# Hybrid mixer: batching both heads of the short query blocks in the two attention branches, an earlier interleaved projection, and a later hand-back of the weight-split engine

A Trainium2 kernel in Tile, reviewed for correctness before it was run.

## The reference

~~~python
import math, functools
import jax, jax.numpy as jnp
from jax import lax
import numpy as np
D_MODEL = 1024
BATCH = 1
SEQ = 512
DEPTH = 2
A_HEADS = 4
A_QK_DIM = 32
A_V_DIM = 2 * A_QK_DIM
B_HEADS = 4
B_HEAD_DIM = 64
C_HEADS = 4
C_HEAD_DIM = 128
CONV_K = 4
CHUNK = 64
Q_BLOCK = 128
D_FF = 2816
A_WIDTH = A_HEADS * A_V_DIM
B_WIDTH = B_HEADS * B_HEAD_DIM
C_WIDTH = C_HEADS * C_HEAD_DIM
MIX_WIDTH = A_WIDTH + B_WIDTH + C_WIDTH
SPLIT_SIZES = (A_HEADS * 2 * A_QK_DIM, A_HEADS * 2 * A_QK_DIM, A_WIDTH, B_WIDTH, B_WIDTH, B_WIDTH, 3 * C_WIDTH, C_WIDTH, C_HEADS, C_HEADS)
N_IN = sum(SPLIT_SIZES)
DEEPNORM_ALPHA = (2.0 * DEPTH) ** 0.25
DEEPNORM_BETA = (8.0 * DEPTH) ** -0.25
LN_EPS = 1e-5
RMS_EPS = 1e-6
kernel_name = 'hybrid_diff_stick_deltanet_macaron'
def layer_norm(x, g, b):
    xf = x.astype(jnp.float32)
    mu = jnp.mean(xf, axis=-1, keepdims=True)
    var = jnp.mean(jnp.square(xf - mu), axis=-1, keepdims=True)
    return ((xf - mu) * lax.rsqrt(var + LN_EPS) * g.astype(jnp.float32) + b.astype(jnp.float32)).astype(x.dtype)
def rms_norm(x, g):
    xf = x.astype(jnp.float32)
    y = xf * lax.rsqrt(jnp.mean(jnp.square(xf), axis=-1, keepdims=True) + RMS_EPS)
    return (y * g.astype(jnp.float32)).astype(x.dtype)
def l2_normalize(x):
    xf = x.astype(jnp.float32)
    return xf * lax.rsqrt(jnp.sum(jnp.square(xf), axis=-1, keepdims=True) + RMS_EPS)
def swiglu(x, w_gu, w_down):
    gate, up = jnp.split(x @ w_gu, 2, axis=-1)
    return (jax.nn.silu(gate) * up) @ w_down
def sweep_query_blocks(block_fn, q):
    b, h, s, d = q.shape
    nb = s // Q_BLOCK
    q_blocks = jnp.moveaxis(q.reshape(b, h, nb, Q_BLOCK, d), 2, 0)
    starts = jnp.arange(nb, dtype=jnp.int32) * Q_BLOCK
    out = lax.map(lambda qs: block_fn(qs[0], qs[1]), (q_blocks, starts))
    return jnp.moveaxis(out, 0, 2).reshape(b, h, s, out.shape[-1])
def diff_attention_block(q_blk, start, k1, k2, v, lam):
    q1, q2 = jnp.split(q_blk, 2, axis=-1)
    t = start + jnp.arange(Q_BLOCK)
    s = jnp.arange(k1.shape[2])
    causal = s[None, :] <= t[:, None]
    scale = A_QK_DIM ** -0.5
    def probs(qi, ki):
        sc = jnp.einsum('bhqd,bhkd->bhqk', qi, ki).astype(jnp.float32) * scale
        return jax.nn.softmax(jnp.where(causal, sc, -jnp.inf), axis=-1)
    w = probs(q1, k1) - lam * probs(q2, k2)
    return jnp.einsum('bhqk,bhkd->bhqd', w.astype(v.dtype), v)
def stick_breaking_block(q_blk, start, k, v):
    t = start + jnp.arange(Q_BLOCK)
    s = jnp.arange(k.shape[2])
    strict = s[None, :] < t[:, None]
    z = jnp.einsum('bhqd,bhkd->bhqk', q_blk, k).astype(jnp.float32) * (B_HEAD_DIM ** -0.5)
    log_stay = jnp.where(strict, jax.nn.log_sigmoid(-z), 0.0)
    log_tail = lax.cumsum(log_stay, axis=3, reverse=True) - log_stay
    w = jnp.where(strict, jnp.exp(jax.nn.log_sigmoid(z) + log_tail), 0.0)
    return jnp.einsum('bhqk,bhkd->bhqd', w.astype(v.dtype), v)
def causal_depthwise_conv(x, w):
    return lax.conv_general_dilated(x, w[:, None, :].astype(x.dtype), window_strides=(1,), padding=[(w.shape[0] - 1, 0)], dimension_numbers=('NWC', 'WIO', 'NWC'), feature_group_count=x.shape[-1])
def gated_delta_rule(q, k, v, g, beta):
    b, h, s, dk = q.shape
    dv = v.shape[-1]
    n = s // CHUNK
    q = q.astype(jnp.float32) * (dk ** -0.5)
    k = k.astype(jnp.float32)
    v = v.astype(jnp.float32)
    chunks = lambda a: a.reshape(b, h, n, CHUNK, *a.shape[3:])
    q, k, v, g, beta = chunks(q), chunks(k), chunks(v), chunks(g), chunks(beta)
    g = jnp.cumsum(g, axis=-1)
    lower = jnp.tril(jnp.ones((CHUNK, CHUNK), dtype=bool))
    strict = jnp.tril(jnp.ones((CHUNK, CHUNK), dtype=bool), -1)
    gdiff = g[..., :, None] - g[..., None, :]
    decay = jnp.where(lower, jnp.exp(jnp.where(lower, gdiff, 0.0)), 0.0)
    k_beta = k * beta[..., None]
    l_mat = jnp.where(strict, jnp.einsum('bhncd,bhned->bhnce', k_beta, k) * decay, 0.0)
    t_mat = l_mat + jnp.eye(CHUNK, dtype=jnp.float32)
    rhs = jnp.concatenate([v * beta[..., None], k_beta * jnp.exp(g)[..., None]], axis=-1)
    sol = lax.linalg.triangular_solve(t_mat, rhs, left_side=True, lower=True, unit_diagonal=True)
    u, w = sol[..., :dv], sol[..., dv:]
    intra = jnp.where(lower, jnp.einsum('bhncd,bhned->bhnce', q, k) * decay, 0.0)
    def step(state, inp):
        q_i, k_i, u_i, w_i, g_i, a_i = inp
        v_new = u_i - jnp.einsum('bhck,bhkv->bhcv', w_i, state)
        out = jnp.einsum('bhck,bhkv->bhcv', q_i * jnp.exp(g_i)[..., None], state) + jnp.einsum('bhcs,bhsv->bhcv', a_i, v_new)
        g_last = g_i[..., -1:]
        state = state * jnp.exp(g_last)[..., None] + jnp.einsum('bhck,bhcv->bhkv', k_i * jnp.exp(g_last - g_i)[..., None], v_new)
        return state, out
    xs = tuple(jnp.moveaxis(a, 2, 0) for a in (q, k, u, w, g, intra))
    state0 = jnp.zeros((b, h, dk, dv), jnp.float32)
    _, out = lax.scan(step, state0, xs)
    return jnp.moveaxis(out, 0, 2).reshape(b, h, s, dv)
def hybrid_mixer(xn, w_in, conv_w, dn_a_log, dn_dt_bias, dn_norm_g, diff_lambda, diff_norm_g, sb_norm_g, w_out, lambda_init):
    b, s, _ = xn.shape
    points = np.cumsum(SPLIT_SIZES)[:-1].tolist()
    qa, ka, va, qb, kb, vb, qkv_c, z_c, beta_c, a_c = jnp.split(xn @ w_in, points, axis=-1)
    heads = lambda t, nh: t.reshape(b, s, nh, -1).transpose(0, 2, 1, 3)
    tokens = lambda t: t.transpose(0, 2, 1, 3).reshape(b, s, -1)
    k1, k2 = jnp.split(heads(ka, A_HEADS), 2, axis=-1)
    lf = diff_lambda.astype(jnp.float32)
    lam = jnp.exp(jnp.sum(lf[0] * lf[1])) - jnp.exp(jnp.sum(lf[2] * lf[3])) + lambda_init
    oa = sweep_query_blocks(functools.partial(diff_attention_block, k1=k1, k2=k2, v=heads(va, A_HEADS), lam=lam), heads(qa, A_HEADS))
    oa = rms_norm(oa, diff_norm_g) * (1.0 - lambda_init)
    ob = sweep_query_blocks(functools.partial(stick_breaking_block, k=heads(kb, B_HEADS), v=heads(vb, B_HEADS)), heads(qb, B_HEADS))
    ob = rms_norm(ob, sb_norm_g)
    qc, kc, vc = jnp.split(jax.nn.silu(causal_depthwise_conv(qkv_c, conv_w)), 3, axis=-1)
    g = -jnp.exp(dn_a_log.astype(jnp.float32)) * jax.nn.softplus(a_c.astype(jnp.float32) + dn_dt_bias.astype(jnp.float32))
    beta = jax.nn.sigmoid(beta_c.astype(jnp.float32))
    oc = gated_delta_rule(l2_normalize(heads(qc, C_HEADS)), l2_normalize(heads(kc, C_HEADS)), heads(vc, C_HEADS), g.transpose(0, 2, 1), beta.transpose(0, 2, 1))
    oc = rms_norm(oc, dn_norm_g) * jax.nn.silu(heads(z_c, C_HEADS).astype(jnp.float32))
    o = jnp.concatenate([tokens(oa).astype(xn.dtype), tokens(ob).astype(xn.dtype), tokens(oc).astype(xn.dtype)], axis=-1)
    return o @ w_out
def setup_inputs(seed: int = 0) -> dict:
    key = jax.random.key(seed)
    ks = jax.random.split(key, 16)
    f32 = jnp.float32
    x = jax.random.normal(ks[0], (BATCH, SEQ, D_MODEL), f32)
    ffn1_w_gu = jax.random.normal(ks[1], (DEPTH, D_MODEL, 2 * D_FF), f32) * D_MODEL ** -0.5
    ffn1_w_down = jax.random.normal(ks[2], (DEPTH, D_FF, D_MODEL), f32) * (D_FF ** -0.5 * DEEPNORM_BETA)
    ffn2_w_gu = jax.random.normal(ks[3], (DEPTH, D_MODEL, 2 * D_FF), f32) * D_MODEL ** -0.5
    ffn2_w_down = jax.random.normal(ks[4], (DEPTH, D_FF, D_MODEL), f32) * (D_FF ** -0.5 * DEEPNORM_BETA)
    ln_g = 1.0 + 0.02 * jax.random.normal(ks[5], (DEPTH, 3, D_MODEL), f32)
    ln_b = 0.02 * jax.random.normal(ks[6], (DEPTH, 3, D_MODEL), f32)
    w_in = jax.random.normal(ks[7], (DEPTH, D_MODEL, N_IN), f32) * D_MODEL ** -0.5
    conv_w = jax.random.normal(ks[8], (DEPTH, CONV_K, 3 * C_WIDTH), f32) * CONV_K ** -0.5
    dn_a_log = jnp.log(jax.random.uniform(ks[9], (DEPTH, C_HEADS), f32, 1.0, 16.0))
    dt = jnp.exp(jax.random.uniform(ks[10], (DEPTH, C_HEADS), f32, math.log(1e-3), math.log(1e-1)))
    dn_dt_bias = dt + jnp.log(-jnp.expm1(-dt))
    dn_norm_g = 1.0 + 0.02 * jax.random.normal(ks[11], (DEPTH, C_HEAD_DIM), f32)
    diff_lambda = 0.1 * jax.random.normal(ks[12], (DEPTH, 4, A_QK_DIM), f32)
    diff_norm_g = 1.0 + 0.02 * jax.random.normal(ks[13], (DEPTH, A_V_DIM), f32)
    sb_norm_g = 1.0 + 0.02 * jax.random.normal(ks[14], (DEPTH, B_HEAD_DIM), f32)
    w_out = jax.random.normal(ks[15], (DEPTH, MIX_WIDTH, D_MODEL), f32) * (MIX_WIDTH ** -0.5 * DEEPNORM_BETA)
    return {'x': x, 'ffn1_w_gu': ffn1_w_gu, 'ffn1_w_down': ffn1_w_down, 'ffn2_w_gu': ffn2_w_gu, 'ffn2_w_down': ffn2_w_down, 'ln_g': ln_g, 'ln_b': ln_b, 'w_in': w_in, 'conv_w': conv_w, 'dn_a_log': dn_a_log, 'dn_dt_bias': dn_dt_bias, 'dn_norm_g': dn_norm_g, 'diff_lambda': diff_lambda, 'diff_norm_g': diff_norm_g, 'sb_norm_g': sb_norm_g, 'w_out': w_out}
def reference(x, ffn1_w_gu, ffn1_w_down, ffn2_w_gu, ffn2_w_down, ln_g, ln_b, w_in, conv_w, dn_a_log, dn_dt_bias, dn_norm_g, diff_lambda, diff_norm_g, sb_norm_g, w_out):
    for l in range(DEPTH):
        lambda_init = 0.8 - 0.6 * math.exp(-0.3 * l)
        x = layer_norm(DEEPNORM_ALPHA * x + 0.5 * swiglu(x, ffn1_w_gu[l], ffn1_w_down[l]), ln_g[l, 0], ln_b[l, 0])
        mix = hybrid_mixer(x, w_in[l], conv_w[l], dn_a_log[l], dn_dt_bias[l], dn_norm_g[l], diff_lambda[l], diff_norm_g[l], sb_norm_g[l], w_out[l], lambda_init)
        x = layer_norm(DEEPNORM_ALPHA * x + mix, ln_g[l, 1], ln_b[l, 1])
        x = layer_norm(DEEPNORM_ALPHA * x + 0.5 * swiglu(x, ffn2_w_gu[l], ffn2_w_down[l]), ln_g[l, 2], ln_b[l, 2])
    return x
_drawn_inputs = setup_inputs
def setup_inputs(seed=0):
    import zlib
    import numpy as np
    out = dict(_drawn_inputs(seed))
    spreads = {}
    factors = {}
    for name, (base, spread) in spreads.items():
        noise = np.random.default_rng([zlib.crc32(name.encode()), seed]).standard_normal(out[name].shape)
        drawn = base * np.exp(spread * noise) if base else spread * noise
        out[name] = __import__('jax').numpy.asarray(drawn.astype(out[name].dtype))
    for name, factor in factors.items():
        out[name] = (out[name] * factor).astype(out[name].dtype)
    return out
~~~

## The kernel before

This version passed the check below.

Parts that the change does not touch are left out, as marked.

~~~python
import math
from contextlib import ExitStack
import numpy as np
import concourse.bass as bass
import concourse.tile as tile
from concourse import mybir
F32 = mybir.dt.float32
F32R = mybir.dt.float32r
BF16 = mybir.dt.bfloat16
I32 = mybir.dt.int32
AF = mybir.ActivationFunctionType
ALU = mybir.AluOpType
P = 128
T = 512
D = 1024
KD = D // P
FF = 2816
NJ = FF // P
DEPTH = 2
ALPHA = (2.0 * DEPTH) ** 0.25
LN_EPS = 1e-5
RMS_EPS = 1e-6
CH = 8
PC = 4
NF = 4
# ... lines 26 to 28 left out
WS = 6
WX = 5
KQV = 27
HALVES = ((0, 256), (256, 512))
class Ctx:
    pass
class Stream:
# ... lines 36 to 55 left out
    def get(self, b, n=1, eng=None):
# ... lines 57 to 59 left out
        if q not in self.parts:
            c = b // CH
            if c not in self.raw:
                r = g.wr.tile([P, CH * P], F32, name="wraw")
# ... lines 64 to 69 left out
            hi = pool.tile([P, PC * P], F32R, name="whi")
            lo = pool.tile([P, PC * P], F32R, name="wlo")
# ... lines 72 to 86 left out
def rsqrt(g, pool, out, x, n, tag):
    nc = g.nc
    t = pool.tile([P, n], F32, name=f"{tag}_t")
# ... lines 90 to 95 left out
class Norm:
# ... lines 97 to 103 left out
    def residual(self, d, behind=None):
        g = self.g
        xhi, xlo = g.x[d]
        t = g.xp.tile([P, T], F32, name="x")
# ... lines 108 to 111 left out
    def start(self):
        g = self.g
        self.acc1 = g.lnp.tile([P, T], F32, name="lt")
        self.acc2 = g.lnp.tile([P, T], F32, name="lt")
        self.piv = g.lnp.tile([P, T], F32, name="lt")
    def add(self, d, ps, lo, hi):
# ... lines 118 to 121 left out
        if d == 0:
            nc.vector.scalar_tensor_tensor(out=t, in0=t, scalar=self.mul, in1=ps, op0=ALU.mult, op1=ALU.add)
            pp = g.ps.tile([P, T], F32, name="pa")
            near = g.lnp.tile([P, T], F32R, name="lt")
# ... lines 126 to 135 left out
        sq = g.lnp.tile([P, T], F32, name="lt")
# ... lines 137 to 140 left out
    def stats(self, lo, hi):
# ... lines 142 to 144 left out
        st = g.ps.tile([P, T], F32, name="pa")
# ... lines 146 to 149 left out
        m = g.sm.tile([P, 2, n], F32, name="ln_m")
# ... lines 151 to 153 left out
        v = g.sm.tile([P, n], F32, name="ln_v")
        self.yn = yn = g.sm.tile([P, 2, n], F32, name="ln_yn")
# ... lines 156 to 160 left out
    def apply(self, lo, hi, final=False):
# ... lines 162 to 167 left out
        def spread():
            bc.append(g.ps.tile([P, T], F32, name="pa"))
# ... lines 170 to 178 left out
        def feature(d):
# ... lines 180 to 189 left out
            if lo == 0:
                self.new[d] = (g.xp.tile([P, T], F32R, name="x"), g.xp.tile([P, T], F32R, name="x"))
# ... lines 192 to 198 left out
def ffn(g, idx, final, mixes):
    nc = g.nc
    st = g.st
    with g.tc.tile_pool(name="ffn", bufs=NJ, reuse_waits="tile") as fp, \
            g.tc.tile_pool(name="pd", bufs=6, space=bass.MemoryType.PSUM, reuse_waits="tile") as g.pd:
# ... lines 204 to 209 left out
        def post(j, pg, pu):
            sg = g.lnp.tile([P, T], F32, name="lt")
            hhi = fp.tile([P, T], F32R, name="hhi")
            hlo = fp.tile([P, T], F32R, name="hlo")
# ... lines 214 to 225 left out
        def pt(i):
            if tiles[i] is None:
                tiles[i] = g.pd.tile([P, T], F32, name="pd")
# ... lines 229 to 287 left out
def full_tile(g, b, pt):
    for k in range(KD):
        mm3(g, pt, g.st.get(b + k), g.x[k], k == 0, k == KD - 1)
def project_norm(g, nm, ksum, final=False, tail=1, loads=(), head=None, bank=None):
    nm.start()
    def steps(lo, hi, ds):
# ... lines 294 to 309 left out
NEG = -1.0e30
HEADS = 4
NC = T // P
SB = 16
SLAB = (P // SB) * (SB * P + SB)
# ... lines 315 to 325 left out
NMASK = 5
# ... lines 327 to 336 left out
def flat(ap):
    return ap.rearrange("p c t -> p (c t)")
def ch(c):
    return slice(c * P, (c + 1) * P)
def mixer(g, l):
# ... lines 342 to 348 left out
    kp = ctx.enter_context(g.tc.tile_pool(name="mix", bufs=KQV, reuse_waits="tile"))
    mp = early.enter_context(g.tc.tile_pool(name="delta", bufs=2, side="right", reuse_waits="tile"))
    at = early.enter_context(g.tc.tile_pool(name="att", bufs=7, side="right", reuse_waits="tile"))
    g.pd = ctx.enter_context(g.tc.tile_pool(name="pd", bufs=2, space=bass.MemoryType.PSUM, reuse_waits="tile"))
    psc = ctx.enter_context(g.tc.tile_pool(name="psc", bufs=2, space=bass.MemoryType.PSUM, reuse_waits="tile"))
    pav = ctx.enter_context(g.tc.tile_pool(name="pav", bufs=1, space=bass.MemoryType.PSUM, reuse_waits="tile"))
    def pd():
        return g.pd.tile([P, T], F32, name="pd")
    def py():
        return psc.tile([P, T], F32, name="psc")
    def pa():
        return g.ps.tile([P, T], F32, name="pa")
    def px():
        return pa().rearrange("p (c t) -> p c t", t=P)
    def tmp():
        return g.lnp.tile([P, NC, P], F32, name="lt")
    def wide(dt=F32):
        return kp.tile([P, T], dt, name="kqv")
    def small(name, shape=(HEADS, NC)):
        return sm.tile([P] + list(shape), F32, name=name, bufs=1)
    table = lastact = None
    def act(**kw):
        nonlocal lastact
        lastact = nc.scalar.activation(**kw)
# ... lines 373 to 385 left out
    V = []
    qb, kb_, qa, ka = [], [], [], []
    def project_v():
        bv = st.take(4 * KD)
        pv = [pd(), pd()] + [pav.tile([P, T], F32, name="pt"), py()]
# ... lines 391 to 401 left out
    def stack(p, dst, f, w, keys):
# ... lines 403 to 412 left out
        for i in range(n):
# ... lines 414 to 420 left out
            dst.append(ts)
    def project_qk(q, k, sc, b, w):
        for keys, dst, f in ((0, q, sc), (1, k, 1.0)):
            p = pd()
# ... lines 425 to 428 left out
    heads_in = [pd(), pd(), py(), pav.tile([P, T], F32, name="po")]
# ... lines 430 to 440 left out
    p = pav.tile([P, T], F32, name="pt")
# ... lines 442 to 448 left out
    def convolved(h, b):
        for w, dst in enumerate((kT, qT, vT)):
# ... lines 451 to 459 left out
            e = g.lnp.tile([P, T], F32, name="lt")
# ... lines 461 to 474 left out
    def products(h):
        bank = py() if h < 2 else pav.tile([P, T], F32, name=("po", "pt")[h - 2])
# ... lines 477 to 480 left out
        nc.vector.tensor_tensor(out=d, in0=pk, in1=mid(g.ident, NC), op=ALU.mult)
        nc.vector.tensor_reduce(out=xs[:, 0, h], in_=d, axis=mybir.AxisListType.X, op=ALU.add)
        nc.vector.tensor_scalar(out=xs[:, 0, h], in0=xs[:, 0, h], scalar1=RMS_EPS, scalar2=None, op0=ALU.add)
    gb = pa()
    for c in range(NC):
        nc.tensor.transpose(out=gb[:, 2 * n * c:2 * n * (c + 1)], in_=ba[:, ch(c)], identity=g.ident[0:2 * n, 0:2 * n])
    gb = gb[:, 0:2 * n * NC].rearrange("p (c x) -> p x c", x=2 * n)
    gv = small("gv2", (n, NC))
# ... lines 489 to 494 left out
    av = small("gav")
    nc.scalar.activation(out=av, in_=v, func=AF.Abs)
    act(out=av, in_=av, func=AF.Exp, scale=-1.0)
    act(out=av, in_=av, func=AF.Ln, bias=1.0)
    nc.vector.scalar_tensor_tensor(out=v, in0=v, scalar=0.0, in1=av, op0=ALU.max, op1=ALU.add)
    ea = small("gea", (HEADS,))
    act(out=ea, in_=g.alog[:, l], func=AF.Exp)
    nc.vector.scalar_tensor_tensor(out=v, in0=v, scalar=-1.0, in1=last(ea, NC), op0=ALU.mult, op1=ALU.mult)
    act(out=beta, in_=beta, func=AF.Exp)
    nc.vector.tensor_scalar(out=beta, in0=beta, scalar1=1.0, scalar2=None, op0=ALU.add)
    nc.vector.reciprocal(out=beta, in_=beta)
    cum = pa()
    ng = HEADS * NC
    nc.tensor.matmul(out=cum[:, 0:ng], lhsT=g.mask[:, 1], rhs=flat(v), start=True, stop=True)
    nc.tensor.matmul(out=cum[:, ng:2 * ng], lhsT=g.ones, rhs=flat(v), start=True, stop=True)
    G = small("G", (2, HEADS, NC))
    fl = "p w h c -> p (w h c)"
# ... lines 512 to 515 left out
    eG = small("eG", (2, HEADS, NC))
    act(out=eG, in_=G, func=AF.Exp)
    neG = small("neG")
    nc.vector.tensor_scalar(out=neG, in0=eG[:, 0], scalar1=-1.0, scalar2=None, op0=ALU.mult)
    ekd = small("ekd")
    nc.vector.tensor_tensor(out=ekd, in0=Gl, in1=Gc, op=ALU.subtract)
    act(out=ekd, in_=ekd, func=AF.Exp)
    rk = ys[:, 0]
    brk, s1, kds, irk, sq_, sq2 = (small(n) for n in ("brk", "s1", "kds", "irk", "sqs", "sq2"))
    def norms(h0, n):
        hs = slice(h0, h0 + n)
        x = sm.tile([P, 2, n, NC], F32, name="nkx")
        y = sm.tile([P, 2, n, NC], F32, name="nky")
        nc.vector.tensor_copy(out=x, in_=xs[:, :, hs])
        rsqrt(g, sm, y.rearrange(fl), x.rearrange(fl), 2 * n * NC, "nk")
        nc.vector.tensor_copy(out=ys[:, :, hs], in_=y)
        nc.vector.tensor_tensor(out=brk[:, hs], in0=beta[:, hs], in1=rk[:, hs], op=ALU.mult)
        nc.vector.tensor_tensor(out=s1[:, hs], in0=brk[:, hs], in1=rk[:, hs], op=ALU.mult)
        nc.vector.tensor_tensor(out=kds[:, hs], in0=ekd[:, hs], in1=rk[:, hs], op=ALU.mult)
        nc.vector.tensor_tensor(out=irk[:, hs], in0=xs[:, 0, hs], in1=rk[:, hs], op=ALU.mult)
        nc.vector.tensor_scalar(out=sq_[:, hs], in0=ys[:, 1, hs], scalar1=float(P) ** -0.5, scalar2=None, op0=ALU.mult)
        nc.vector.tensor_tensor(out=sq2[:, hs], in0=sq_[:, hs], in1=sq_[:, hs], op=ALU.mult)
    intra, LTs = [None] * HEADS, [None] * HEADS
    def triangle(h):
        pg = px()
        for c in range(NC):
            nc.tensor.transpose(out=pg[:, c], in_=Gc[:, h, c:c + 1].to_broadcast([P, P]), identity=g.ident)
        dt = tmp()
        nc.vector.tensor_tensor(out=dt, in0=pg, in1=mid(g.mask[:, 0], NC), op=ALU.add)
        eg = tmp()
        act(out=eg, in_=pg, func=AF.Exp)
        for c in range(NC):
            act(out=dt[:, c], in_=dt[:, c], func=AF.Exp, bias=negG[:, h, c:c + 1])
        pk = kk[h]
        LT = mp.tile([P, NC, P], F32, name="inv", bufs=10)
# ... lines 551 to 555 left out
        for c in range(NC):
            nc.tensor.matmul(out=pq[:, c], lhsT=kT[h][:, ch(c)], rhs=qT[h][:, ch(c)], start=True, stop=True)
        intra[h] = mp.tile([P, NC, P], F32, name="intra", bufs=4)
        for c in range(NC):
# ... lines 560 to 563 left out
    XT, X = [None] * HEADS, [None] * HEADS
    def base(h0, n):
        q = n * NC * P // SB
        U = mp.tile([q, SB, SB], F32, name="blk")
        nc.sync.dma_start(out=U, in_=diagonals(g.scr[0], h0, n))
        Y = mp.tile([q, SB, SB], F32, name="blk")
        tt = mp.tile([q, SB * SB // 4], F32, name="blkt", bufs=1)
        nc.gpsimd.memset(Y, 0.0)
        nc.gpsimd.memset(Y.rearrange("p i j -> p (i j)")[:, 0:SB * SB:SB + 1], 1.0)
        for k in range(SB - 1, 0, -1):
            w = SB - k
            t = tt[:, 0:k * w].rearrange("p (i j) -> p i j", j=w)
            nc.vector.tensor_tensor(out=t, in0=U[:, 0:k, k:k + 1].to_broadcast([q, k, w]),
                                    in1=Y[:, k:k + 1, k:SB].to_broadcast([q, k, w]), op=ALU.mult)
            nc.vector.tensor_tensor(out=Y[:, 0:k, k:SB], in0=Y[:, 0:k, k:SB], in1=t, op=ALU.subtract)
        nc.sync.dma_start(out=diagonals(g.scr[1], h0, n), in_=Y)
        nc.vector.tensor_copy(out=U, in_=Y.rearrange("p i j -> p j i"))
        nc.sync.dma_start(out=diagonals(g.scr[2], h0, n), in_=U)
        for h in range(h0, h0 + n):
            XT[h] = mp.tile([P, NC, P], F32, name="XT", bufs=4)
            nc.sync.dma_start(out=XT[h], in_=slabs(g.scr[1], h))
            X[h] = mp.tile([P, NC, P], F32, name="inv", bufs=10)
            nc.sync.dma_start(out=X[h], in_=slabs(g.scr[2], h))
    def double(h):
# ... lines 588 to 590 left out
        for c in range(NC):
            nc.tensor.matmul(out=pt[:, c], lhsT=lx[:, c], rhs=X[h][:, c], start=True, stop=True)
        Y = mp.tile([P, NC, P], F32, name="inv", bufs=10)
        nc.scalar.copy(out=Y, in_=pt)
        pt = px()
        for c in range(NC):
            nc.tensor.matmul(out=pt[:, c], lhsT=Y[:, c], rhs=XT[h][:, c], start=True, stop=True)
        nc.vector.tensor_tensor(out=XT[h], in0=XT[h], in1=pt, op=ALU.subtract)
        pt = px()
        for c in range(NC):
            nc.tensor.transpose(out=pt[:, c], in_=XT[h][:, c], identity=g.ident)
        nc.scalar.copy(out=X[h], in_=pt)
    vb, kd = [None] * HEADS, [None] * HEADS
    def join(h, m):
        corners = [(slice(b, b + m), slice(b + m, b + 2 * m)) for b in range(0, P, 2 * m)]
        pt = px()
        for c in range(NC):
            for lo, hi in corners:
                nc.tensor.matmul(out=pt[hi, c, lo], lhsT=LTs[h][lo, c, hi], rhs=X[h][lo, c, lo], start=True, stop=True)
        Y = mp.tile([P, NC, P], F32, name="inv", bufs=10)
        for lo, hi in corners:
            nc.scalar.copy(out=Y[hi, :, lo], in_=pt[hi, :, lo])
        pt = px()
        for c in range(NC):
            for lo, hi in corners:
                nc.tensor.matmul(out=pt[lo, c, hi], lhsT=Y[hi, c, lo], rhs=XT[h][hi, c, hi], start=True, stop=True)
        for lo, hi in corners:
            nc.vector.tensor_tensor(out=XT[h][lo, :, hi], in0=XT[h][lo, :, hi], in1=pt[lo, :, hi], op=ALU.subtract)
        if 2 * m < P:
            n = P // 2
            pt = px()
            for c in range(NC):
                nc.tensor.transpose(out=pt[0:n, c, 0:n], in_=XT[h][0:n, c, 0:n], identity=g.ident[0:n, 0:n])
            nc.scalar.copy(out=X[h][0:n, :, 0:n], in_=pt[0:n, :, 0:n])
    def operands(h):
        pn = px()
        for c in range(NC):
            nc.tensor.transpose(out=pn[:, c], in_=kT[h][:, ch(c)], identity=g.ident)
        kd[h] = mp.tile([P, NC, P], F32, name="inv", bufs=10)
        nc.vector.tensor_tensor(out=kd[h], in0=pn, in1=last(kds[:, h], P), op=ALU.mult)
        pn = px()
        for c in range(NC):
            nc.tensor.transpose(out=pn[:, c], in_=vT[h][:, ch(c)], identity=g.ident)
        vb[h] = mp.tile([P, NC, P], F32, name="inv", bufs=10)
        nc.vector.tensor_tensor(out=vb[h], in0=pn, in1=last(irk[:, h], P), op=ALU.mult)
    def scan(hp, c, S):
        n = len(hp)
        if c:
            pv = pa().rearrange("p (h t) -> p h t", t=P)
            for i, h in enumerate(hp):
                nc.tensor.matmul(out=pv[:, i], lhsT=kT[h][:, ch(c)], rhs=S[:, i], start=True, stop=True)
            for i, h in enumerate(hp):
                nc.vector.scalar_tensor_tensor(out=vb[h][:, c], in0=pv[:, i], scalar=neG[:, h, c:c + 1], in1=vb[h][:, c],
                                               op0=ALU.mult, op1=ALU.add)
        pv = pa().rearrange("p (h t) -> p h t", t=P)
        for i, h in enumerate(hp):
            nc.tensor.matmul(out=pv[:, i], lhsT=XT[h][:, c], rhs=vb[h][:, c], start=True, stop=True)
        vn = mp.tile([P, n, P], F32, name="vn", bufs=4)
        nc.vector.tensor_tensor(out=vn, in0=pv[:, 0:n], in1=last(brk[:, hp[0]:hp[0] + n, c], P), op=ALU.mult)
        Sn = None
        if c < NC - 1:
            ps = pa().rearrange("p (h t) -> p h t", t=P)
            for i, h in enumerate(hp):
                nc.tensor.matmul(out=ps[:, i], lhsT=kd[h][:, c], rhs=vn[:, i], start=True, stop=True)
            Sn = mp.tile([P, n, P], F32, name="S", bufs=4)
            if c == 0:
                nc.vector.tensor_copy(out=Sn, in_=ps[:, 0:n])
            else:
                for i, h in enumerate(hp):
                    nc.vector.scalar_tensor_tensor(out=Sn[:, i], in0=S[:, i], scalar=eG[:, 1, h, c:c + 1], in1=ps[:, i],
                                                   op0=ALU.mult, op1=ALU.add)
        po = pa().rearrange("p (h t) -> p h t", t=P)
        for i, h in enumerate(hp):
            if c:
                nc.tensor.matmul(out=po[:, i], lhsT=qT[h][:, ch(c)], rhs=S[:, i], start=True, stop=False)
            nc.tensor.matmul(out=po[:, i], lhsT=intra[h][:, c], rhs=vn[:, i], start=c == 0, stop=True)
        return Sn, po
    oc = []
    later = []
    def emit(hp, cs, o):
        n = len(hp)
        hs = slice(hp[0], hp[0] + n)
        c2 = slice(cs[0], cs[0] + 2)
        sq = tmp()
        nc.scalar.activation(out=sq, in_=o, func=AF.Square)
        ms = sm.tile([P, n, 2], F32, name="oms")
        f = sm.tile([P, n, 2], F32, name="of")
        msf, ff = (x.rearrange("p h c -> p (h c)") for x in (ms, f))
        nc.vector.tensor_reduce(out=msf, in_=sq, axis=mybir.AxisListType.X, op=ALU.add)
        nc.vector.scalar_tensor_tensor(out=ms, in0=ms, scalar=1.0 / P, in1=sq2[:, hs, c2], op0=ALU.mult, op1=ALU.mult)
        nc.vector.tensor_scalar(out=msf, in0=msf, scalar1=RMS_EPS, scalar2=None, op0=ALU.add)
        rsqrt(g, sm, ff, msf, 2 * n, "orr")
        nc.vector.tensor_tensor(out=f, in0=f, in1=sq_[:, hs, c2], op=ALU.mult)
        nc.vector.tensor_tensor(out=o, in0=o, in1=last(ff, P), op=ALU.mult)
        def turn():
            pt = pa()
            for i in range(2 * n):
                nc.tensor.transpose(out=pt[:, ch(i)], in_=o[:, i], identity=g.ident)
            r = slice(cs[0] * P, (cs[0] + 2) * P)
            for i, h in enumerate(hp):
                nc.scalar.mul(out=oc[h][:, r], in_=pt[:, 2 * i * P:2 * (i + 1) * P], mul=g.dng[:, l:l + 1])
        return turn
    def state(pairs):
        n = len(pairs)
        S, o, turn = [None] * n, [None] * n, [None] * n
        for c in range(NC):
            for i, hp in enumerate(pairs):
                if c % 2 == 0:
                    o[i] = mp.tile([P, 2 * len(hp), P], F32, name="o", bufs=3)
                S[i], po = scan(hp, c, S[i])
                nc.scalar.copy(out=o[i].rearrange("p (h c) t -> p h c t", c=2)[:, :, c % 2], in_=po[:, 0:len(hp)])
                if turn[i]:
                    turn[i]()
                    turn[i] = None
                if c % 2:
                    turn[i] = emit(hp, (c - 1, c), o[i])
        later.extend(turn)
    nm = Norm(g, 3 * l + 1, ALPHA, LN_EPS)
    def triangles():
        for h in range(HEADS):
            products(h)
        norms(0, HEADS)
        for h in range(HEADS):
            triangle(h)
        base(0, HEADS)
    def delta():
        for h in range(HEADS):
            double(h)
        for m in (P // 4, P // 2):
            for h in range(HEADS):
                join(h, m)
    def outputs():
        for h in range(HEADS):
            operands(h)
        oc.extend(g.xp.tile([P, T], F32, name="x") for _ in range(HEADS))
        state(((0, 1), (2, 3)))
    oab = [None] * 4
    def scores(q, k, qt, i, which):
        n = (qt + 1) * P
        dgn = ch(qt)
        sc = py()
        for j, t in enumerate(k[i]):
            nc.tensor.matmul(out=sc[:, 0:n], lhsT=q[i][0][:, dgn], rhs=t[:, 0:n], start=j == 0, stop=False)
        nc.tensor.matmul(out=sc[:, dgn], lhsT=g.identb, rhs=g.maskb[:, which], start=False, stop=True)
        return sc
    def attend(which, j, between=None):
        po = pav.tile([P, T], F32, name="po")
        su = sm.tile([P, NC, 2, 2], F32, name="su")
        units = [(qt, i) for qt in (2, 3, 1, 0) for i in range(2)]
        for n, (qt, i) in enumerate(units):
            nxt = unit(which, qt, 2 * j + i, po, su[:, qt, i], P * qt + 64 * i)
            while len(later) > 1:
                later.pop(0)()
            later.append(nxt)
            if between and n == 3:
                between()
        later.append(lambda: finish(which, j, po, su))
    def unit(which, qt, h, po, su, col):
        n = (qt + 1) * P
        def values(w):
            pt = pav.tile([P, T], F32, name="pt")
            for k in range(qt + 1):
                nc.tensor.transpose(out=pt[:, ch(k)], in_=w[:, ch(k)], identity=g.ident)
            wT = at.tile([P, T], F32, name="at")
            nc.scalar.copy(out=wT[:, 0:n], in_=pt[:, 0:n])
            vc = 256 * which + 64 * h
            for k in range(qt + 1):
                nc.tensor.matmul(out=po[:, col:col + 64], lhsT=wT[:, ch(k)], rhs=V[k][:, vc:vc + 64],
                                 start=k == 0, stop=k == qt)
        def diff():
            mx = sm.tile([P, 2], F32, name="mx")
            pr = []
            for i in range(2):
                sc = scores(qa, ka, qt, 2 * h + i, 0)
                nc.vector.tensor_reduce(out=mx[:, i:i + 1], in_=sc[:, 0:n], axis=mybir.AxisListType.X, op=ALU.max, negate=True)
                p = at.tile([P, T], F32, name="at")
                act(out=p[:, 0:n], in_=sc[:, 0:n], func=AF.Exp, bias=mx[:, i:i + 1], accum_out=su[:, i:i + 1])
                pr.append(p)
            cf = sm.tile([P, 2], F32, name="cf")
            nc.vector.reciprocal(out=cf[:, 0:1], in_=su[:, 1:2])
            nc.vector.scalar_tensor_tensor(out=cf[:, 1:2], in0=su[:, 0:1], scalar=g.nlam[:, l:l + 1], in1=cf[:, 0:1],
                                           op0=ALU.mult, op1=ALU.mult)
            p1, p2 = pr
            nc.vector.scalar_tensor_tensor(out=p1[:, 0:n], in0=p2[:, 0:n], scalar=cf[:, 1:2], in1=p1[:, 0:n],
                                           op0=ALU.mult, op1=ALU.add)
            return lambda: values(p1)
        def stick():
            sc = scores(qb, kb_, qt, h, 1)
            e = at.tile([P, T], F32, name="at")
            nc.scalar.activation(out=e[:, 0:n], in_=sc[:, 0:n], func=AF.Abs)
            act(out=e[:, 0:n], in_=e[:, 0:n], func=AF.Exp, scale=-1.0)
            act(out=e[:, 0:n], in_=e[:, 0:n], func=AF.Ln, bias=1.0)
            nc.vector.scalar_tensor_tensor(out=e[:, 0:n], in0=sc[:, 0:n], scalar=0.0, in1=e[:, 0:n], op0=ALU.max, op1=ALU.add)
            cs = e
            back = e[:, 0:n][:, ::-1]
            nc.vector.tensor_tensor_scan(out=cs[:, 0:n][:, ::-1], data0=back, data1=back, initial=0.0, op0=ALU.add, op1=ALU.bypass)
            nc.vector.tensor_tensor(out=cs[:, 0:n], in0=sc[:, 0:n], in1=cs[:, 0:n], op=ALU.subtract)
            act(out=cs[:, 0:n], in_=cs[:, 0:n], func=AF.Exp)
            return lambda: values(cs)
        return stick() if which else diff()
    def finish(which, j, po, su):
        o = at.tile([P, T], F32, name="at")
        nc.scalar.copy(out=o, in_=po)
        sq = at.tile([P, T], F32, name="at")
        nc.scalar.activation(out=sq, in_=o, func=AF.Square)
        ms = sm.tile([P, 8], F32, name="ams")
        f = sm.tile([P, 8], F32, name="af")
        nc.vector.tensor_reduce(out=ms, in_=sq.rearrange("p (h t) -> p h t", t=64), axis=mybir.AxisListType.X, op=ALU.add)
        if which:
            nc.vector.tensor_scalar(out=ms, in0=ms, scalar1=1.0 / 64, scalar2=RMS_EPS, op0=ALU.mult, op1=ALU.add)
        else:
            rs = sm.tile([P, 8], F32, name="ars")
            nc.vector.reciprocal(out=rs, in_=su.rearrange("p q h i -> p (q h) i")[:, :, 0])
            nc.vector.tensor_tensor(out=ms, in0=ms, in1=rs, op=ALU.mult)
            nc.vector.scalar_tensor_tensor(out=ms, in0=ms, scalar=1.0 / 64, in1=rs, op0=ALU.mult, op1=ALU.mult)
            nc.vector.tensor_scalar(out=ms, in0=ms, scalar1=RMS_EPS, scalar2=None, op0=ALU.add)
        rsqrt(g, sm, f, ms, 8, "arr")
        if not which:
            nc.vector.tensor_tensor(out=f, in0=f, in1=rs, op=ALU.mult)
        ov = o.rearrange("p (h t) -> p h t", t=64)
        nc.vector.tensor_tensor(out=ov, in0=ov, in1=last(f, 64), op=ALU.mult)
        later.append(lambda: turned(which, j, o))
    def turned(which, j, o):
        pt = pav.tile([P, T], F32, name="pt")
        for k in range(NC):
            nc.tensor.transpose(out=pt[:, ch(k)], in_=o[:, ch(k)], identity=g.ident)
        gain = g.sbg if which else g.dfg
        t = oab[2 * which + j] = g.xp.tile([P, T], F32, name="x")
        nc.scalar.mul(out=t, in_=pt, mul=gain[:, l:l + 1])
    zs = []
    def gate(n):
        bz = st.take(n * KD)
        for i in range(n):
            p = pd()
            full_tile(g, bz + i * KD, p)
            z = wide()
            nc.scalar.copy(out=z, in_=p)
            zs.append(z)
    parts = []
    def split(o, eng=None):
        hi, lo = wide(F32R), wide(F32R)
        for a, b in HALVES:
            nc.scalar.copy(out=hi[:, a:b], in_=o[:, a:b])
            (eng or nc.vector).tensor_tensor(out=lo[:, a:b], in0=o[:, a:b], in1=hi[:, a:b].bitcast(F32), op=ALU.subtract)
        parts.append((hi, lo))
    def flush():
        while later:
            later.pop(0)()
    attend(1, 0)
    attend(1, 1)
    flush()
    b0 = st.take(12 * KD)
    for h in range(HEADS):
        convolved(h, b0 + 3 * h * KD)
        squares(h)
    bp = st.take(4 * KD)
    project_qk(qa, ka, 32.0 ** -0.5, bp, 32)
    triangles()
    attend(0, 0, lambda: project_qk(qa, ka, 32.0 ** -0.5, bp + 2 * KD, 32))
    delta()
    attend(0, 1)
    flush()
    outputs()
    gate(HEADS)
    silus(zs)
    flush()
    for o in oab:
        split(o, nc.gpsimd)
    for h in range(HEADS):
        nc.vector.tensor_tensor(out=oc[h], in0=oc[h], in1=zs[h], op=ALU.mult)
    for d in range(KD):
        nm.residual(d)
    st.eng = st.queue = None
    early.close()
    g.more_weights()
    st.use([g.ws] * WS, [g.wx] * 2)
    bo = st.take(KD * KD)
    for o in oc:
        split(o)
    order = list(range(KD))
    def ksum(pt, d, a, b):
        for i, k in enumerate(order):
            mm3(g, pt, st.get(bo + d * KD + k), [x[:, a:b] for x in parts[i]], i == 0, i == KD - 1)
            yield
    turns = []
    def bank(shape, dt, name):
        turns.append(0)
        return ((lambda: pav.tile(shape, dt, name="po")), (lambda: pav.tile(shape, dt, name="pt")), pd, py)[len(turns) % 4]()
    def head():
        tiles = [pd(), pd(), py(), py()]
        for a, b in ((0, 4), (4, KD)):
            for d, p in enumerate(tiles):
                for i in range(a, b):
                    mm3(g, p, st.get(bo + d * KD + order[i]), parts[i], i == 0, i == KD - 1)
                if b == KD:
                    for i in range(0, KD, PC):
                        st.get(bo + (d + 4) * KD + i)
                    nm.add(d, p, 0, T)
            if b < KD:
                for d in range(4):
                    st.get(bo + d * KD + PC)
                st.use([g.ws] * 3 + [g.wx] * 5)
    def ahead(*pools):
        def f():
            st.use(pools)
            for _ in pools:
                st.get(nxt.pop(0), eng=nc.gpsimd)
        return f
    nxt = [st.at + i * PC for i in range(2 * NF)]
    project_norm(g, nm, ksum, False, 4, ((0, ahead(g.ws, g.ws, g.ws)), (KD, ahead(g.ws, g.ws)), (2 * KD, ahead(g.ws, g.wx)), (3 * KD, ahead(g.wx))), head, bank)
    ctx.close()
def program(ctx, tc, a, out, mixer=None):
    g = Ctx()
    g.tc = tc
    g.nc = nc = tc.nc
    g.out = out
    g.a = a
    cp = ctx.enter_context(tc.tile_pool(name="const", bufs=1))
    g.cp = cp
    g.dp = ctx.enter_context(tc.tile_pool(name="scratch", bufs=1, space=bass.MemoryType.DRAM))
    g.wr = ctx.enter_context(tc.tile_pool(name="wr", bufs=2))
    g.ws = ctx.enter_context(tc.tile_pool(name="ws", bufs=WS))
    g.xp = ctx.enter_context(tc.tile_pool(name="xp", bufs=24))
    g.lnp = ctx.enter_context(tc.tile_pool(name="lnp", bufs=5))
    g.sm = ctx.enter_context(tc.tile_pool(name="sm", bufs=2))
    g.ps = ctx.enter_context(tc.tile_pool(name="ps", bufs=2, space=bass.MemoryType.PSUM, reuse_waits="tile"))
    g.st = Stream(g, a["w"])
    g.ones = cp.tile([P, P], F32, name="ones")
    nc.gpsimd.memset(g.ones, 1.0)
    g.ident = cp.tile([P, P], F32, name="ident")
    nc.gpsimd.affine_select(out=g.ident, in_=g.ones, pattern=[[-1, P]], compare_op=ALU.is_equal, fill=0.0,
                            base=0, channel_multiplier=1)
    def after(later, first, sync=False):
        kind = mybir.DependencyClass.Sync if sync else mybir.DependencyClass.NoSync
        tc.add_manual_dep(later.ins, first.ins.name, mybir.DependencyInfo(kind, mybir.DependencyReason.DATA), reason="order")
    g.after = after
    nln = DEPTH * 3 * KD
    g.lng = cp.tile([P, nln], F32, name="lng")
    g.lnb = cp.tile([P, nln], F32, name="lnb")
    small = ("conv", "dtb", "alog", "dng", "dfg", "sbg")
    for nm in small:
        setattr(g, nm, cp.tile(list(a[nm].shape), F32, name=nm))
    g.mask = cp.tile([P, NMASK - 2, P], F32, name="mask")
    g.maskb = cp.tile([P, 2, P], BF16, name="maskb")
    g.identb = cp.tile([P, P], BF16, name="identb")
    nc.vector.tensor_copy(out=g.identb, in_=g.ident)
    g.ba = cp.tile([P, DEPTH, KD, 4 * HEADS], F32R, name="ba")
    g.nlam = cp.tile([P, DEPTH], F32, name="nlam")
    n = HEADS * NC * SLAB // P
    zero = cp.tile([P, n // 16], F32, name="zero")
    nc.gpsimd.memset(zero, 0.0)
    g.scr = [g.dp.tile([P, n], F32, name=f"scr{i}") for i in range(3)]
    def constants():
        def load(out, in_):
            g.after(nc.gpsimd.dma_start(out=out, in_=in_), g.mark, True)
        raw = g.lnp.tile(list(a["ba"].shape), F32, name="lt")
        load(raw, a["ba"])
        part = g.ba[:, :, :, 0:2 * HEADS]
        nc.scalar.copy(out=part, in_=raw)
        nc.vector.tensor_tensor(out=g.ba[:, :, :, 2 * HEADS:], in0=raw, in1=part.bitcast(F32), op=ALU.subtract)
        load(g.lng, a["lng"])
        load(g.lnb, a["lnb"])
# ... lines 953 to 955 left out
        lb = g.lnp.tile([P, DEPTH, 4, 32], F32, name="lt")
        load(lb, a["lamb"])
        mb = g.lnp.tile([P, 2, P], F32, name="lt")
        load(mb, a["mask"][:, NMASK - 2:NMASK])
        nc.vector.tensor_copy(out=g.maskb, in_=mb)
        for l in range(DEPTH):
            init = 0.8 - 0.6 * math.exp(-0.3 * l)
# ... lines 963 to 965 left out
            le = g.sm.tile([P, 2], F32, name="lam")
            nc.vector.tensor_reduce(out=le, in_=dv[:, :, 0], axis=mybir.AxisListType.X, op=ALU.add)
            nc.scalar.activation(out=le, in_=le, func=AF.Exp)
            lv = g.nlam[:, l:l + 1]
            nc.vector.tensor_tensor(out=lv, in0=le[:, 1:2], in1=le[:, 0:1], op=ALU.subtract)
            nc.vector.tensor_scalar(out=lv, in0=lv, scalar1=-init, scalar2=None, op0=ALU.add)
        for t in g.scr[1:]:
# ... lines 973 to 975 left out
    def more_weights():
        g.wx = g.wctx.enter_context(tc.tile_pool(name="wx", bufs=WX, side="right", reuse_waits="tile"))
    g.more_weights = more_weights
    more_weights()
    g.x = []
    g.st.use([g.ws])
    with tc.tile_pool(name="x0", bufs=KD) as x0:
        for k in range(KD):
# ... lines 984 to 986 left out
            t = x0.tile([P, T], F32, name="x0")
            nc.sync.dma_start(out=t, in_=a["xT"][k * P:(k + 1) * P])
            hi = g.xp.tile([P, T], F32R, name="x")
            lo = g.xp.tile([P, T], F32R, name="x")
            nc.scalar.copy(out=hi, in_=t)
            nc.vector.tensor_tensor(out=lo, in0=t, in1=hi.bitcast(F32), op=ALU.subtract)
            g.x.append((hi, lo))
    g.pending = ()
    for l in range(DEPTH):
        ffn(g, 3 * l, False, True)
        if mixer:
            mixer(g, l)
        ffn(g, 3 * l + 2, l == DEPTH - 1, False)
    g.wctx.close()
def blocks(w):
    k, n = w.shape
    return w.reshape(k // P, P, n // P, P).transpose(2, 0, 1, 3)
def pack_gu(w):
    b = blocks(w)
    return np.stack([b[:NJ], b[NJ:]], axis=1).reshape(-1, P, P)
def pack(parts):
    w = np.concatenate([p.reshape(-1, P, P) for p in parts], axis=0)
    n = -w.shape[0] % CH
    if n:
        w = np.concatenate([w, np.zeros((n, P, P), w.dtype)], axis=0)
    return np.ascontiguousarray(w.reshape(-1, CH, P, P).transpose(0, 2, 1, 3)).reshape(-1, P, CH * P)
def split_in(w):
    qa, ka, va, qb, kb, vb, c, z, b, a = np.split(w, np.cumsum([256, 256, 256, 256, 256, 256, 1536, 512, 4])[:9].tolist(), axis=1)
    c = blocks(c)
    heads = [[c[4 + h], c[h], c[8 + h]] for h in range(HEADS)]
    pairs = lambda q, k: [x[j] for j in range(2) for x in (blocks(q), blocks(k))]
    v = np.concatenate([va, vb], axis=1).reshape(KD, P, 4, P).transpose(0, 2, 1, 3)
    return pairs(qb, kb) + [v] + sum(heads, []) + pairs(qa, ka) + [blocks(z)]
def kernel(**inputs):
    import concourse.bacc as _bacc
# ... lines 1022 to 1025 left out
    def cols(v):
        return np.ascontiguousarray(v.reshape(-1, P).T)
    parts = []
    for l in range(DEPTH):
        parts += [pack_gu(i["ffn1_w_gu"][l]), blocks(i["ffn1_w_down"][l])]
        parts += split_in(i["w_in"][l])
        parts += [blocks(i["w_out"][l]), pack_gu(i["ffn2_w_gu"][l]), blocks(i["ffn2_w_down"][l])]
    cw = i["conv_w"].reshape(DEPTH, 4, 3, HEADS, P)[:, :, [1, 0, 2]]
    arrays = {
        "w": pack(parts),
        "ba": np.ascontiguousarray(i["w_in"][:, :, -2 * HEADS:].reshape(DEPTH, KD, P, 2 * HEADS).transpose(2, 0, 1, 3)),
        "xT": np.ascontiguousarray(i["x"][0].T),
# ... lines 1038 to 1044 left out
        "dfg": cols(np.tile(i["diff_norm_g"], (1, 2))),
        "sbg": cols(np.tile(i["sb_norm_g"], (1, 2))),
        "mask": const_masks(),
    }
    nc = _bacc.Bacc("TRN2", target_bir_lowering=False, num_devices=1, dynamic_dma_scratch_size=4096)
    a = {k: nc.dram_tensor(f"in_{k}", v.shape, F32, kind="ExternalInput").ap() for k, v in arrays.items()}
    out = nc.dram_tensor("out", (D, T), F32, kind="ExternalOutput").ap()
# ... lines 1052 to 1056 left out
~~~

## The change

For query blocks 0 and 1 a score row has only 128 or 256 columns, so four or two such rows fit into one PSUM bank. The change handles both heads of such a block in one unit. They share the max reduction (diff branch, `qt=0`), the elementwise chain (stick branch), the transpose bank and its evacuation copy, which lowers the instruction count, while blocks 2 and 3 stay one head per unit. The interleaved second q/k projection moves one unit earlier. The stream's split-engine setting is kept through the first half of the output projection's weight loads, which leaves the Vector engine more room there.

~~~diff
--- before.py
+++ after.py
@@ -724,70 +724,87 @@
             operands(h)
         oc.extend(g.xp.tile([P, T], F32, name="x") for _ in range(HEADS))
         state(((0, 1), (2, 3)))
     oab = [None] * 4
-    def scores(q, k, qt, i, which):
-        n = (qt + 1) * P
+    def scores(out, q, k, qt, i, which):
         dgn = ch(qt)
-        sc = py()
         for j, t in enumerate(k[i]):
-            nc.tensor.matmul(out=sc[:, 0:n], lhsT=q[i][0][:, dgn], rhs=t[:, 0:n], start=j == 0, stop=False)
-        nc.tensor.matmul(out=sc[:, dgn], lhsT=g.identb, rhs=g.maskb[:, which], start=False, stop=True)
-        return sc
+            nc.tensor.matmul(out=out, lhsT=q[i][0][:, dgn], rhs=t[:, 0:(qt + 1) * P], start=j == 0, stop=False)
+        nc.tensor.matmul(out=out[:, dgn], lhsT=g.identb, rhs=g.maskb[:, which], start=False, stop=True)
     def attend(which, j, between=None):
         po = pav.tile([P, T], F32, name="po")
         su = sm.tile([P, NC, 2, 2], F32, name="su")
-        units = [(qt, i) for qt in (2, 3, 1, 0) for i in range(2)]
-        for n, (qt, i) in enumerate(units):
-            nxt = unit(which, qt, 2 * j + i, po, su[:, qt, i], P * qt + 64 * i)
+        units = [(2, (0,)), (2, (1,)), (3, (0,)), (3, (1,)), (1, (0, 1)), (0, (0, 1))]
+        for n, (qt, hs) in enumerate(units):
+            nxt = unit(which, qt, j, hs, po, su)
             while len(later) > 1:
                 later.pop(0)()
             later.append(nxt)
-            if between and n == 3:
+            if between and n == 2:
                 between()
         later.append(lambda: finish(which, j, po, su))
-    def unit(which, qt, h, po, su, col):
+    def unit(which, qt, j, hs, po, su):
         n = (qt + 1) * P
-        def values(w):
+        m = len(hs)
+        heads = [2 * j + i for i in hs]
+        def values(ws):
             pt = pav.tile([P, T], F32, name="pt")
-            for k in range(qt + 1):
-                nc.tensor.transpose(out=pt[:, ch(k)], in_=w[:, ch(k)], identity=g.ident)
+            for i, w in enumerate(ws):
+                for k in range(qt + 1):
+                    nc.tensor.transpose(out=pt[:, i * n + k * P:i * n + (k + 1) * P], in_=w[:, ch(k)], identity=g.ident)
             wT = at.tile([P, T], F32, name="at")
-            nc.scalar.copy(out=wT[:, 0:n], in_=pt[:, 0:n])
-            vc = 256 * which + 64 * h
-            for k in range(qt + 1):
-                nc.tensor.matmul(out=po[:, col:col + 64], lhsT=wT[:, ch(k)], rhs=V[k][:, vc:vc + 64],
-                                 start=k == 0, stop=k == qt)
+            nc.scalar.copy(out=wT[:, 0:m * n], in_=pt[:, 0:m * n])
+            for i, h in enumerate(heads):
+                vc = 256 * which + 64 * h
+                col = P * qt + 64 * hs[i]
+                for k in range(qt + 1):
+                    nc.tensor.matmul(out=po[:, col:col + 64], lhsT=wT[:, i * n + k * P:i * n + (k + 1) * P],
+                                     rhs=V[k][:, vc:vc + 64], start=k == 0, stop=k == qt)
+        def parts(x, c):
+            return [x[:, i * n:(i + 1) * n] for i in range(c)]
         def diff():
-            mx = sm.tile([P, 2], F32, name="mx")
+            mx = sm.tile([P, 4], F32, name="mx")
+            todo = [(h, i) for h in range(m) for i in range(2)]
+            per = T // n
             pr = []
-            for i in range(2):
-                sc = scores(qa, ka, qt, 2 * h + i, 0)
-                nc.vector.tensor_reduce(out=mx[:, i:i + 1], in_=sc[:, 0:n], axis=mybir.AxisListType.X, op=ALU.max, negate=True)
+            for a in range(0, 2 * m, per):
+                now = todo[a:a + per]
+                c = len(now)
+                sc = py()
+                for (h, i), o in zip(now, parts(sc, c)):
+                    scores(o, qa, ka, qt, 2 * heads[h] + i, 0)
+                nc.vector.tensor_reduce(out=mx[:, a:a + c], in_=sc[:, 0:c * n].rearrange("p (c t) -> p c t", t=n),
+                                        axis=mybir.AxisListType.X, op=ALU.max, negate=True)
                 p = at.tile([P, T], F32, name="at")
-                act(out=p[:, 0:n], in_=sc[:, 0:n], func=AF.Exp, bias=mx[:, i:i + 1], accum_out=su[:, i:i + 1])
-                pr.append(p)
-            cf = sm.tile([P, 2], F32, name="cf")
-            nc.vector.reciprocal(out=cf[:, 0:1], in_=su[:, 1:2])
-            nc.vector.scalar_tensor_tensor(out=cf[:, 1:2], in0=su[:, 0:1], scalar=g.nlam[:, l:l + 1], in1=cf[:, 0:1],
+                for b, ((h, i), o, y) in enumerate(zip(now, parts(sc, c), parts(p, c))):
+                    act(out=y, in_=o, func=AF.Exp, bias=mx[:, a + b:a + b + 1], accum_out=su[:, qt, hs[h], i:i + 1])
+                    pr.append(y)
+            cf = sm.tile([P, 2, 2], F32, name="cf")
+            sv = su[:, qt, hs[0]:hs[0] + m]
+            nc.vector.reciprocal(out=cf[:, 0:m, 0], in_=sv[:, :, 1])
+            nc.vector.scalar_tensor_tensor(out=cf[:, 0:m, 1], in0=sv[:, :, 0], scalar=g.nlam[:, l:l + 1], in1=cf[:, 0:m, 0],
                                            op0=ALU.mult, op1=ALU.mult)
-            p1, p2 = pr
-            nc.vector.scalar_tensor_tensor(out=p1[:, 0:n], in0=p2[:, 0:n], scalar=cf[:, 1:2], in1=p1[:, 0:n],
-                                           op0=ALU.mult, op1=ALU.add)
-            return lambda: values(p1)
+            for h in range(m):
+                p1, p2 = pr[2 * h:2 * h + 2]
+                nc.vector.scalar_tensor_tensor(out=p1, in0=p2, scalar=cf[:, h, 1:2], in1=p1, op0=ALU.mult, op1=ALU.add)
+            return lambda: values(pr[::2])
         def stick():
-            sc = scores(qb, kb_, qt, h, 1)
+            sc = py()
+            for h, o in zip(heads, parts(sc, m)):
+                scores(o, qb, kb_, qt, h, 1)
+            sc = sc[:, 0:m * n]
             e = at.tile([P, T], F32, name="at")
-            nc.scalar.activation(out=e[:, 0:n], in_=sc[:, 0:n], func=AF.Abs)
-            act(out=e[:, 0:n], in_=e[:, 0:n], func=AF.Exp, scale=-1.0)
-            act(out=e[:, 0:n], in_=e[:, 0:n], func=AF.Ln, bias=1.0)
-            nc.vector.scalar_tensor_tensor(out=e[:, 0:n], in0=sc[:, 0:n], scalar=0.0, in1=e[:, 0:n], op0=ALU.max, op1=ALU.add)
-            cs = e
-            back = e[:, 0:n][:, ::-1]
-            nc.vector.tensor_tensor_scan(out=cs[:, 0:n][:, ::-1], data0=back, data1=back, initial=0.0, op0=ALU.add, op1=ALU.bypass)
-            nc.vector.tensor_tensor(out=cs[:, 0:n], in0=sc[:, 0:n], in1=cs[:, 0:n], op=ALU.subtract)
-            act(out=cs[:, 0:n], in_=cs[:, 0:n], func=AF.Exp)
-            return lambda: values(cs)
+            cs = e[:, 0:m * n]
+            nc.scalar.activation(out=cs, in_=sc, func=AF.Abs)
+            act(out=cs, in_=cs, func=AF.Exp, scale=-1.0)
+            act(out=cs, in_=cs, func=AF.Ln, bias=1.0)
+            nc.vector.scalar_tensor_tensor(out=cs, in0=sc, scalar=0.0, in1=cs, op0=ALU.max, op1=ALU.add)
+            for y in parts(e, m):
+                back = y[:, ::-1]
+                nc.vector.tensor_tensor_scan(out=back, data0=back, data1=back, initial=0.0, op0=ALU.add, op1=ALU.bypass)
+            nc.vector.tensor_tensor(out=cs, in0=sc, in1=cs, op=ALU.subtract)
+            act(out=cs, in_=cs, func=AF.Exp)
+            return lambda: values(parts(e, m))
         return stick() if which else diff()
     def finish(which, j, po, su):
         o = at.tile([P, T], F32, name="at")
         nc.scalar.copy(out=o, in_=po)
@@ -859,9 +876,9 @@
     for h in range(HEADS):
         nc.vector.tensor_tensor(out=oc[h], in0=oc[h], in1=zs[h], op=ALU.mult)
     for d in range(KD):
         nm.residual(d)
-    st.eng = st.queue = None
+    st.queue = None
     early.close()
     g.more_weights()
     st.use([g.ws] * WS, [g.wx] * 2)
     bo = st.take(KD * KD)
@@ -888,8 +905,9 @@
                     nm.add(d, p, 0, T)
             if b < KD:
                 for d in range(4):
                     st.get(bo + d * KD + PC)
+                st.eng = None
                 st.use([g.ws] * 3 + [g.wx] * 5)
     def ahead(*pools):
         def f():
             st.use(pools)
~~~

## The check

The check is the build for the chip, then a run in the instruction-level simulator with its race detector on. The run must end, and the outputs must be finite and agree with the reference within bounds. The ways it can end:

A. it passes
B. a data race: two accesses to the same memory (SBUF, PSUM or DRAM) that nothing orders, a PSUM bank conflict among them
C. a semaphore race: a wait that different increments can meet, or an increment or clear that is not ordered with a wait and can change what the wait sees
D. deadlock or hang: instructions wait on each other for ever, whether the build finds the cycle, the simulator stops, or the run times out
E. NaN or inf turns up in an output or on the way
F. wrong values: finite, but they differ from the reference by more than the check allows
G. a read of memory that was never written or still holds another tile's data, or an access out of bounds
H. the build refuses the kernel: no space, an operand or instruction that the hardware rules do not allow, or a check of the builder such as low-precision accumulation
I. the chip stops the program with an error

## The review, before the run

**Several accumulation groups in one PSUM bank.** This is the main new risk.
- `scores` now writes `parts(sc, c)`. That is 2×256 columns for `qt=1`, and 4×128 (diff) or 2×128 (stick) for `qt=0`, so never more than 512.
- A later group's `start=j == 0` clears the written bits of the whole bank, as the Trainium skill's page "PSUM — Partial Sum Buffer" describes, but it leaves the data alone.
- This is harmful only if an earlier group is still open. Each `scores` call ends with the `stop=True` mask matmul before the next begins.
- Same-bank accesses within one tile are kept in order. The old `scan` already relies on this: its two-matmul groups in `po[:, i]` share a bank and passed.
- The mask goes to `out[:, dgn]`, local to the part, with `dgn = ch(qt)` inside `(qt+1)*P` columns. This is correct.

**Index mapping.**
- `todo` with `per = T // n` gives `per` = 1, 1, 2, 4 for `qt` = 2, 3, 1, 0.
- For `qt=1`, `a` is 0 and 2, and `mx[:, a:a + c]` fills 4 columns. `mx` is now `[P, 4]`.
- The score index `2 * heads[h] + i` equals the old `2 * h + i`.
- `su[:, qt, hs[h], i:i + 1]` is right for `hs=(1,)`. `sv` starts at `hs[0]`, and `cf[:, h, 1:2]` matches `cf[:, 0:m, 1]`.
- `pr[2 * h:2 * h + 2]` pairs the two maps of one head, and `pr[::2]` passes the combined ones.
- In `values`, transposes land at `i * n + k * P`, and the `wT` slices use the same offsets. `col = P * qt + 64 * hs[i]` and `vc` are the old values. `finish` still reads `(q h)` in that order.

**Stick branch.** Abs, Exp, Ln and the subtraction are elementwise, so joining two heads is safe. The scan must not cross heads, and it runs once per part through `y[:, ::-1]`. All `m * n` columns of `sc` are written before the Abs.

**Python scope.** `parts` inside `unit` hides the mixer's list only locally; `split` and `ksum` still use the list. The deferred lambdas close over per-call names.

**Slots of `at` (7).**
- The diff unit for `qt=1` now holds two tiles until its `values`, where before each unit held one.
- The worst point there is the next attend's first unit: two tiles for `qt=1`, one for `qt=0`, two new ones, and a `wT` once the second new tile is free. That is at most 6.
- In the steady part, six score tiles plus a `wT` reach 7 even without early release. No cycle.

**PSUM slots.** `psc` keeps two banks, each drained inside its unit. `pt` and `po` keep one each. `finish` of one attend is still popped before the next attend's first `values` writes the new `po`.

**Earlier `between`.** `project_qk` appends heads 2 and 3, which only `attend(0, 1)` uses. The units for `qt` 1 and 0 still follow it, as before, so the `kqv` tiles held at that moment are the same.

**`st.eng`.** It is cleared inside `head` after the first-half matmuls and the second-half gets. `project_norm` receives `head`, so the clear should be reached. The elided `Stream.get` presumably uses it to pick the split engine. `ahead` already passes `eng=nc.gpsimd`, and the mixer used the setting for its own weights. The operands are SBUF tiles with tracked dependencies.

**Shapes and space.** `tensor_reduce` on `[P, c, n]` into `[P, c]` follows existing uses; `c=1` is benign. `cf` and `mx` grow by 8 bytes per partition each. Each DVE instruction has at most one PSUM tensor input.

**Numerics.** Each score row keeps its own max, sum and masking. Nothing new can overflow.

The least trusted place is the shared score bank, together with the elided stream code behind `st.eng`.

A 0.88, B 0.02, C 0.01, D 0.03, E 0.01, F 0.02, G 0.01, H 0.02, I 0.00

Forecast: A

## The result

The version passed the check. It also gave the right result on a Trainium2 chip.

## Why

The run passed, and the chip gave the right result. What follows explains why the riskiest places hold.

**Several score groups in one bank.** For `qt=1` two groups of 256 columns share a `psc` tile. For `qt=0` it is up to four groups of 128. A `start` clears the written bits of the whole bank and keeps the data outside its own output, as the Trainium skill's page "PSUM — Partial Sum Buffer" states.

What keeps the sums right is the order inside `scores`. The `j` loop runs to its end, and the matmul with `start=False, stop=True` adds the mask before the caller's `for (h, i), o in zip(now, parts(sc, c))` opens the next part. No group is ever open when a neighbour's `start` arrives.

Issuing the masks in a second loop over the parts would have broken this. In each part but the last, the mask matmul would then find its bits cleared and overwrite the 128 diagonal columns with the mask alone. On a chip the scores there would be lost, and the result would be finite and wrong. That variant was not run.

**What may be joined and what may not.** The max reduction views the bank as `"p (c t) -> p c t"` with `t=n`, so each map keeps its own row maximum. Each Exp stays separate, because it needs its own `bias=mx[:, a + b:a + b + 1]` and its own `accum_out`. One Exp over the whole bank would have given every map the same bias and a single sum.

In the stick branch the scan runs per part (`for y in parts(e, m)`). A single reversed scan over `m * n` columns would carry the second head's total into the first head's log tail. The other steps are elementwise, so joining two heads changes nothing in them.

**Indices.** `pr` is filled in the order of `todo`, head first and map second, across the trips over `a`. So `pr[2 * h:2 * h + 2]` is one head's pair. With `qt=1` the trips are `a=0` and `a=2`, and `mx` needs its four columns. Left at `[P, 2]`, the second trip's slice would have run outside the tile.

In `values` the transposes and the `wT` slices use the same `i * n + k * P`. The output column uses `hs[i]`, not `i`, which matters for units with `hs=(1,)`.

**The name `parts`.** The mixer binds `parts = []` before the first `attend`. The helper is a function local to `unit`, so the deferred `values(parts(e, m))` still finds the function, while `split` and `ksum` find the list. Had the helper been defined at mixer level under that name, the later list would have replaced it.

**Slots.** In a diff unit for `qt=1`, `pr[::2]` points into two `at` tiles, so both live until its `values`. With up to three units' tiles (at most two each) and one `wT`, the count stays within the pool's 7. It also does when `finish` takes `o` and `sq` beside two units' tiles and one `wT`. In code order, the old `po` is read by `finish` before the next attend's first `values` writes the new one. The list `later` is popped from the front, so this order holds.

**The earlier projection.** `between` now runs after three units instead of four. It appends heads 2 and 3, while `attend(0, 0)` uses `2 * j + i`, which is 0 or 1.

**What stays unsettled.** `Stream.get` is elided, so how `st.eng` acts there is not read from code. The pass shows that the later clear is harmless, but not by what steps. No run isolates any one part of the change, and nothing shown gives the numerical margin or a timing.

## On a chip

A simulator pass leaves open whether the silicon clears and sets the written bits as modelled when several groups follow one another in one bank; the skill's PSUM page says a mistake there gives wrong numbers with no error. Here the reported chip run settled it for this kernel with a right result, and the code fits the rule because each group is closed before the next `start`.

## The review in hindsight

The forecast was right. The step that decided it was "Each `scores` call ends with the `stop=True` mask matmul before the next begins", taken together with the bank-wide clear of the bits. The per-part scan and the head-first order of `todo` closed two other ways to wrong values.

Two points were looser than they read. The review says the units for `qt` 1 and 0 follow the earlier `between` "as before"; in fact the second `qt=3` unit now follows it as well. This is harmless, because that unit uses head 1 only. The precedent in `scan` is fair for closed groups sharing a bank, but its groups end inside one loop body, so it supports the argument without replacing the reading of `scores`.

The remark on `st.eng` was marked as a presumption, which suits code that is left out.

## What to carry to other kernels

When several small accumulation groups are packed into one PSUM bank, check that each group, including any trailing mask or bias matmul, is finished before the next group's `start`, because that start clears the written bits of the whole bank in the quadrants it writes. When heads are batched along the free dimension, sort the instructions into elementwise ones with no per-head scalar operand, which may be joined, and scans such as this one, instructions that take a per-row `bias=` or `scalar=` operand that differs between the heads, and sums taken through `accum_out`, which must stay per head. Then recount live tiles, since a batched unit may keep more tiles until its deferred consumer runs.
